# A change to a kernel

A Trainium2 kernel in raw Bass. Each change is traced through the code before it is run; then its result is given, and at the end why.

## The inputs

From the reference program:

~~~python
D_MODEL = 1024
BATCH = 1
SEQ = 1024
DEPTH = 1
HEAD_DIM = 64
SB_HEADS = 8
SB_WIDTH = SB_HEADS * HEAD_DIM
CONV_GROUPS = 4
CONV_WIDTH_CH = CONV_GROUPS * HEAD_DIM
MEM_HEADS = 4
MEM_WIDTH = MEM_HEADS * HEAD_DIM
MIX_WIDTH = SB_WIDTH + CONV_WIDTH_CH + MEM_WIDTH
N_MEM = 256
CONV_K = 3
SB_BLOCK = 128
EPS = 1e-6
SPLIT_POINTS = [
    SB_WIDTH,
    2 * SB_WIDTH,
    3 * SB_WIDTH,
    3 * SB_WIDTH + CONV_WIDTH_CH,
    3 * SB_WIDTH + 2 * CONV_WIDTH_CH,
    3 * SB_WIDTH + 3 * CONV_WIDTH_CH,
    3 * SB_WIDTH + 3 * CONV_WIDTH_CH + MEM_WIDTH,
]
PROJ_WIDTH = 3 * SB_WIDTH + 3 * CONV_WIDTH_CH + MEM_WIDTH + MIX_WIDTH
_first_inputs = first_inputs
_narrow_inputs = first_inputs
GRID_W = 64
CTX_LEN = 256
N_Q_HEADS = 8
N_KV_HEADS = 2
Q_GROUP = N_Q_HEADS // N_KV_HEADS
ATT_Q_W = N_Q_HEADS * HEAD_DIM
ATT_KV_W = N_KV_HEADS * HEAD_DIM
Q_BLOCK = 128
ROPE_THETA = 10000.0
ROPE_AXIS_DIM = HEAD_DIM // 2
HY_W = D_MODEL // 4
HY_ORDER = 2
HY_SHORT = 3
def setup_inputs(seed=0):
    out = dict(first_inputs(seed))
    for name, value in second_inputs(seed + 1).items():
        if name != "x":
            out[name + "_2"] = value
    for name, value in third_inputs(seed + 2).items():
        if name != "x":
            out[name + "_3"] = value
    return out
def setup_inputs(seed=0):
    import zlib
    import numpy as np
    out = dict(_drawn_inputs(seed))
    spreads = {}
    factors = {'ctx_2': 8.0,
     'c_ctx_2': 4.371,
     'norm1_g_2': 7.047,
     'norm2_g_2': 7.163,
     'q_gain_2': 8.0,
     'k_gain_2': 8.0,
     'hy_short_b_2': 8.0,
     'hy_f_b1_2': 7.163,
     'hy_f_b2_2': 6.294,
     'hy_f_freq_2': 8.0}
    for name, (base, spread) in spreads.items():
        noise = np.random.default_rng([zlib.crc32(name.encode()), seed]).standard_normal(out[name].shape)
        drawn = base * np.exp(spread * noise) if base else spread * noise
        out[name] = jnp.asarray(drawn.astype(out[name].dtype))
    for name, factor in factors.items():
        out[name] = (out[name] * factor).astype(out[name].dtype)
    return out
~~~

## The kernel

This version passes the check below. Parts that the changes do not touch are left out, as marked.

~~~python
from contextlib import ExitStack
import numpy as np
import concourse.bass as bass
from concourse import mybir
from concourse.bass import ds
F32 = mybir.dt.float32
I32 = mybir.dt.int32
U32 = mybir.dt.uint32
ALU = mybir.AluOpType
ACT = mybir.ActivationFunctionType
AX = mybir.AxisListType
P = 128
T = 1024
HALF = 512
D = 1024
KD = D // P
# ... lines 17 to 32 left out
    def sb(self, name, shape, dt=F32):
        return self.ctx.enter_context(self.nc.sbuf_tensor(f"{self.name}_{name}", shape, dt))
    def ps(self, name, shape):
        return self.ctx.enter_context(self.nc.psum_tensor(f"{self.name}_{name}", shape, F32))
    def sem(self, name):
        self.sems.append(self.nc.alloc_semaphore(f"{self.name}_{name}"))
        return self.sems[-1]
    def block(self):
        return self.ctx.enter_context(self.nc.Block())
# ... lines 42 to 56 left out
    rest = [(n // 2, n % 2, min(P, n_cols - n * P)) for n in range(2 * full_pairs, n_tiles)]
# ... lines 58 to 77 left out
        block = ph.block()
# ... lines 79 to 193 left out
def stream_gemm_phase(nc, name, w_dram, act_dram, out_dram):
    KC, N = act_dram.shape[0] // P, w_dram.shape[1]
    NT = N // P
# ... lines 197 to 204 left out
        loaded = [ph.sem(f"loaded{r}") for r in range(RING)]
        hi_ready, w_lo_ready = ph.sem("hi_ready"), ph.sem("w_lo_ready")
        x_lo_ready = [ph.sem(f"x_lo_ready{h}") for h in range(2)]
        summed, copied, stored = ph.sem("summed"), ph.sem("copied"), ph.sem("stored")
        block = ph.block()
# ... lines 210 to 238 left out
        def _(pool):
            for c in range(KC):
                r, s = c % RING, c % 2
                pool.wait_ge(hi_ready, 2 * c + 2)
                nc.gpsimd.tensor_tensor(x_part[s][1][:, HALF:T], x_sb[r][:, HALF:T], x_part[s][0][:, HALF:T].bitcast(F32),
                                        ALU.subtract).then_inc(x_lo_ready[1], 1)
# ... lines 245 to 258 left out
        def _(act):
            act.wait_ge(summed, KC)
            for n in range(NT):
                for h in range(2):
                    nc.scalar.activation(out_sb[n][:, h * HALF:(h + 1) * HALF], acc[n][h][:, :], ACT.Copy).then_inc(copied, 1)
def transpose_phase(nc, name, ident, src_dram, dst, tokens):
    KC = src_dram.shape[1] // P
# ... lines 266 to 268 left out
        rows = [ph.sb(f"rows{s}", [P, KC * P]) for s in range(2)]
# ... lines 270 to 273 left out
        block = ph.block()
        @block.sync
        def _(sp):
            def load(i, s):
                sp.dma_start(rows[s][:, :], src_dram[ds((i * 2 + s) * P, P), :]).then_inc(rows_loaded[s], 16)
            for s in range(2):
                load(0, s)
            if pairs > 1:
                with sp.Fori(1, pairs) as i:
                    for s in range(2):
                        sp.wait_ge(turned_ready[s], i * NB)
                        load(i, s)
# ... lines 286 to 297 left out
        def _(dve):
            for s in range(2):
                dve.sem_inc(copied[s], NB)
            with dve.Fori(0, pairs) as i:
                for s in range(2):
                    for b in range(NB):
                        dve.wait_ge(turned_ready[s], i * NB + (b + 1))
                        nc.vector.tensor_copy(dst[:, 4 * b:4 * b + 4, ds((i * 2 + s) * P, P)],
                                              turned[s][b][:, :, :]).then_inc(copied[s], 1)
def norm_phase(nc, name, sum_matrix, src, dst, groups, g_vecs, tokens=T, scale_cols=None, shift_cols=None, src_dram=None,
               store_dram=None, eps=EPS, bound=ALU.add):
    chunks = [c for g, _ in groups for c in g]
    KC = len(chunks)
    SQUARES = 4
    halves = [(h, min(HALF, tokens - h)) for h in range(0, tokens, HALF)]
    with Phase(nc, name) as ph:
# ... lines 314 to 321 left out
        ln_ready, inv_ready, scaled, shifted = ph.sem("ln_ready"), ph.sem("inv_ready"), ph.sem("scaled"), ph.sem("shifted")
        stored = ph.sem("stored")
        block = ph.block()
# ... lines 325 to 397 left out
        def _(dve):
# ... lines 399 to 407 left out
            def finish(k):
# ... lines 409 to 412 left out
                for c in groups[g][0]:
                    if g_vecs:
                        nc.vector.scalar_tensor_tensor(out=dst[:, c, t0:t0 + tn], in0=src[:, c, t0:t0 + tn], scalar=gain[:, c:c + 1],
                                                       in1=inv[k % 2][:, 0:tn], op0=ALU.mult, op1=ALU.mult).then_inc(scaled, 1)
                    else:
                        nc.vector.tensor_tensor(dst[:, c, t0:t0 + tn], src[:, c, t0:t0 + tn], inv[k % 2][:, 0:tn],
                                                ALU.mult).then_inc(scaled, 1)
# ... lines 420 to 430 left out
def load_columns(eng, dst, vec, sem):
    eng.dma_start(dst, vec.rearrange("(c p) -> p c", p=P), allow_slow_non_contiguous=True).then_inc(sem, 16)
def attend_phase(nc, name, ident, n_heads, parts, v_src, out_dram, out_row0, dv, nk, scale, causal_mask=None):
    NQ, NB = T // P, nk // P
    TILES = 2 * NQ
# ... lines 436 to 438 left out
    def blocks(i):
        return i + 1 if causal_mask is not None else NB
    with Phase(nc, name) as ph:
# ... lines 442 to 449 left out
            vT_sb, v_sb = vT_sb * 2, v_sb * 2
        probs = [ph.sb(f"probs{b}", [P, nk]) for b in range(2)]
        probsT = [ph.sb(f"probsT{b}", [P, NB, P]) for b in range(2)]
        out_sb = [ph.sb(f"out{s}", [P, T]) for s in range(2)]
# ... lines 454 to 460 stand in the diff
        v_turned, v_ready = ph.sem("v_turned"), ph.sem("v_ready")
        scores_ready, top_ready, neg_ready = ph.sem("scores_ready"), ph.sem("top_ready"), ph.sem("neg_ready")
        probs_ready, inv_ready, divided = ph.sem("probs_ready"), ph.sem("inv_ready"), ph.sem("divided")
        turned_ready, turned_copied, o_ready = ph.sem("turned_ready"), ph.sem("turned_copied"), ph.sem("o_ready")
        o_copied, stored = ph.sem("o_copied"), [ph.sem(f"stored{s}") for s in range(2)]
        zeroed = ph.sem("zeroed")
        v_turns = [0] if v_one else [0, NQ - 1]
        block = ph.block()
# ... lines 469 to 471 left out
        def _(sp):
# ... lines 473 to 481 left out
            if pairs > 1:
                with sp.Fori(1, pairs) as pair:
                    sp.wait_ge(scores_ready, pair * TILES)
# ... lines 485 to 487 left out
        def _(pe):
            if any(narrow):
                pe.wait_ge(zeroed, 2 * sum(narrow))
            with pe.Fori(0, pairs) as pair:
                def score(j):
# ... lines 493 to 495 left out
                            pe.wait_ge(loaded[x], pair * (16 * NL) + 16 * NL)
                    if i == 0 and (s == 0 or not v_one):
                        if s == 1:
                            pe.wait_ge(turned_copied, pair * TILES + (j - 1))
# ... lines 500 to 518 stand in the diff
                    s, i = tiles[j]
                    pe.wait_ge(divided, pair * TILES + (j + 1))
                    if j >= 1:
                        pe.wait_ge(turned_copied, pair * TILES + j)
                    if j in v_turns:
                        pe.wait_ge(v_ready, pair * len(v_turns) + (v_turns.index(j) + 1))
                    for b in range(blocks(i)):
                        tr = nc.tensor.transpose(turned[:, b, :], probs[j % 2][:, b * P:(b + 1) * P], ident[:, :])
                    tr.then_inc(turned_ready, 1)
                def product(j):
                    s, i = tiles[j]
                    pe.wait_ge(turned_copied, pair * TILES + (j + 1))
                    if i % 4 == 0 and j >= 8:
                        pe.wait_ge(o_copied, pair * 4 + (j // 4 - 1))
                    for b in range(blocks(i)):
                        mm = nc.tensor.matmul(o_ps[i // 4][0:dv, (i % 4) * P:(i % 4 + 1) * P], v_sb[s][:, b, v0(s):v0(s) + dv],
                                              probsT[j % 2][:, b, :], start=(b == 0), stop=(b == blocks(i) - 1))
                    mm.then_inc(o_ready, 1)
                for j in range(TILES + 2):
                    if j < TILES:
                        score(j)
                    if 1 <= j <= TILES:
# ... lines 541 to 545 left out
        def _(dve):
            with dve.Fori(0, pairs) as pair:
                def inverse(j):
                    dve.wait_ge(probs_ready, pair * TILES + (j + 1))
                    nc.vector.reciprocal(inv[j % 2][:, :], total[j % 2][:, :]).then_inc(inv_ready, 1)
                def maximum(j):
                    s, i = tiles[j]
                    if i == 0 and (s == 0 or not v_one):
# ... lines 554 to 560 stand in the diff
                    s, i = tiles[j]
                    dve.wait_ge(turned_ready, pair * TILES + (j + 1))
                    if j >= 2:
                        dve.wait_ge(o_ready, pair * TILES + (j - 1))
                    nc.vector.tensor_copy(probsT[j % 2][:, 0:blocks(i), :], turned[:, 0:blocks(i), :]).then_inc(turned_copied, 1)
                for j in range(TILES + 1):
                    if j >= 1:
                        inverse(j - 1)
                    if j < TILES:
# ... lines 570 to 573 left out
        def _(act):
            for s in range(2):
                act.sem_inc(stored[s], 16)
            with act.Fori(0, pairs) as pair:
                def leave(g):
                    s, h = g // 2, g % 2
                    act.wait_ge(o_ready, pair * TILES + 4 * (g + 1))
# ... lines 581 to 585 left out
                        act.dma_start(out_dram[ds((pair * 2 + s) * dv + out_row0, dv), :], out_sb[s][0:dv, :]).then_inc(stored[s], 16)
                for j in range(TILES + 2):
                    if j < TILES:
                        act.wait_ge(neg_ready, pair * TILES + (j + 1))
# ... lines 590 to 596 stand in the diff
                                             scale=inv[j % 2][:, :]).then_inc(divided, 1)
                    if j >= 5 and (j - 5) % 4 == 0:
                        leave((j - 5) // 4)
            for s in range(2):
                act.wait_ge(stored[s], 16 * pairs + 16)
        @block.gpsimd
        def _(pool):
            for n in range(len(parts)):
                if narrow[n]:
                    for s in range(2):
                        h = 64 * (1 - s)
                        nc.gpsimd.memset(q_sb[s][n][h:h + 64, :], 0.0).then_inc(zeroed, 1)
def stick_phase(nc, name, ident, strict, neg_future, neg_upper, neg_ones, qT, kT, vT, out_dram, n_heads):
# ... lines 610 to 614 left out
    def col0(j):
# ... lines 616 to 623 left out
    with Phase(nc, name) as ph:
# ... lines 625 to 637 left out
        zeroed, loaded, scaled = ph.sem("zeroed"), ph.sem("loaded"), ph.sem("scaled")
# ... lines 639 to 642 left out
        o_copied, stored = ph.sem("o_copied"), [ph.sem(f"stored{s}") for s in range(2)]
        block = ph.block()
# ... lines 645 to 794 left out
        loaded = ph.sem("loaded")
        block = ph.block()
        @block.sync
        def _(sp):
            for dst, src in pairs:
                sp.dma_start(dst, src).then_inc(loaded, 16)
            sp.wait_ge(loaded, 16 * len(pairs))
def short_conv_phase(nc, name, n_pairs, src, gate_before, gate_after, w, b, left, out):
    n_chunks = 2 * n_pairs
    with Phase(nc, name) as ph:
        taps, bias = ph.sb("taps", [P, n_chunks, 3]), ph.sb("bias", [P, n_chunks])
        z = [ph.sb(f"z{s}", [P, T + 2]) for s in range(2)]
        before = [ph.sb(f"before{s}", [P, T]) for s in range(2)]
        after = [ph.sb(f"after{s}", [P, T]) for s in range(2)]
        acc = [ph.sb(f"acc{s}", [P, T]) for s in range(2)]
        coef_loaded, padded = ph.sem("coef_loaded"), ph.sem("padded")
        loaded, used = [ph.sem(f"loaded{s}") for s in range(2)], [ph.sem(f"used{s}") for s in range(2)]
        stored, done = [ph.sem(f"stored{s}") for s in range(2)], ph.sem("done")
        block = ph.block()
# ... lines 814 to 835 left out
        def _(dve):
            for s in range(2):
                if left:
                    nc.vector.memset(z[s][:, 0:left], 0.0).then_inc(padded, 1)
                if left < 2:
                    nc.vector.memset(z[s][:, left + T:], 0.0).then_inc(padded, 1)
            dve.wait_ge(padded, 2 * ((left > 0) + (left < 2)))
# ... lines 843 to 845 left out
            with dve.Fori(0, n_pairs) as i:
                for s in range(2):
# ... lines 848 to 858 left out
                    link(nc.vector.tensor_scalar(acc[s][:, :], z[s][:, 0:T], tap(0), bias[:, ds(i * 2 + s, 1)],
# ... lines 860 to 865 left out
                    dve.sem_inc(used[s], 1)
        @block.scalar
        def _(act):
            with act.Fori(0, n_pairs) as i:
                for s in range(2):
                    act.wait_ge(used[s], i + 1)
# ... lines 872 to 907 stand in the diff
    steps = [(n, c, h) for n, c in enumerate(chunks) for h in range(2)]
    with Phase(nc, name) as ph:
        moved = [ph.ps(f"moved{b}", [P, HALF]) for b in range(2)]
        sin_part = [ph.sb(f"sin_part{b}", [P, HALF]) for b in range(2)]
        cos_part = [ph.sb(f"cos_part{b}", [P, HALF]) for b in range(2)]
        out = [ph.sb(f"out{n}", [P, T]) for n in range(len(chunks))]
        moved_ready, parts_ready, out_ready, stored = ph.sem("moved_ready"), ph.sem("parts_ready"), ph.sem("out_ready"), ph.sem("stored")
        block = ph.block()
        @block.tensor
        def _(pe):
            for j, (n, c, h) in enumerate(steps):
                if j >= 2:
                    pe.wait_ge(parts_ready, 2 * (j - 1))
                nc.tensor.matmul(moved[j % 2][:, :], rot[:, :], src[:, c, h * HALF:(h + 1) * HALF], start=True,
                                 stop=True).then_inc(moved_ready, 1)
        @block.vector
        def _(dve):
            for j, (n, c, h) in enumerate(steps):
                t = slice(h * HALF, (h + 1) * HALF)
                if j >= 2:
                    dve.wait_ge(out_ready, j - 1)
                nc.vector.tensor_tensor(cos_part[j % 2][:, :], src[:, c, t], cos[:, t], ALU.mult).then_inc(parts_ready, 1)
# ... lines 930 to 934 left out
        def _(sp):
            for n in range(len(chunks)):
                sp.wait_ge(out_ready, 2 * n + 2)
                rows = dst_rows[n]
                sp.dma_start(rows, out[n][0:rows.shape[0], :]).then_inc(stored, 16)
            sp.wait_ge(stored, 16 * len(chunks))
def mod_phase(nc, name, ident, c_rows, w_mod, b_mod, cols):
    N = w_mod.shape[1]
    n_pairs = N // HALF // 2
    w_view = w_mod.rearrange("(c p) n -> p c n", p=P)
    with Phase(nc, name) as ph:
        cond, sig, silu = ph.sb("cond", [P, KD, 2]), ph.sb("sig", [P, KD, 2]), ph.sb("silu", [P, KD, 2])
        w_sb = [ph.sb(f"w{s}", [P, KD, HALF]) for s in range(2)]
        bias = [ph.sb(f"bias{s}", [2, HALF]) for s in range(2)]
        rows = [ph.sb(f"rows{s}", [2, HALF]) for s in range(2)]
        acc = [ph.ps(f"acc{s}", [2, HALF]) for s in range(2)]
        turned = [ph.ps(f"turned{s}", [P, 4, 2]) for s in range(2)]
        cond_loaded, sig_ready, silu_ready = ph.sem("cond_loaded"), ph.sem("sig_ready"), ph.sem("silu_ready")
        loaded, acc_ready = [ph.sem(f"loaded{s}") for s in range(2)], [ph.sem(f"acc_ready{s}") for s in range(2)]
        rows_ready, turned_ready = [ph.sem(f"rows_ready{s}") for s in range(2)], [ph.sem(f"turned_ready{s}") for s in range(2)]
        cols_ready = [ph.sem(f"cols_ready{s}") for s in range(2)]
        block = ph.block()
# ... lines 957 to 972 left out
        def _(act):
            act.wait_ge(cond_loaded, 32)
            nc.scalar.activation(sig[:, :, :], cond[:, :, :], ACT.Sigmoid).then_inc(sig_ready, 1)
        @block.tensor
        def _(pe):
            pe.wait_ge(silu_ready, 1)
            with pe.Fori(0, n_pairs) as i:
                for s in range(2):
                    pe.wait_ge(loaded[s], i * 48 + 48)
                    pe.wait_ge(cols_ready[s], i + 1)
                    for c in range(KD):
                        mm = nc.tensor.matmul(acc[s][:, :], silu[:, c, :], w_sb[s][:, c, :], start=(c == 0), stop=(c == KD - 1))
# ... lines 985 to 1009 left out
    for _ in range(2):
# ... lines 1011 to 1027 left out
def filter_phase(nc, name, ones, featsT, w1, b1, w2, b2, w3, freq, decay, decay_back, even, odd, inv_norm):
    F, E = w1.shape[1], w1.shape[0]
    NT = T // P
    with Phase(nc, name) as ph:
# ... lines 1032 to 1042 left out
        loaded, pre_ready, done, hidden_ready = ph.sem("loaded"), ph.sem("pre_ready"), ph.sem("done"), ph.sem("hidden_ready")
        decay_loaded, taps_ready = [ph.sem(f"decay_loaded{s}") for s in range(2)], ph.sem("taps_ready")
        filt_ready, size_ready, summed, pair_ready = ph.sem("filt_ready"), ph.sem("size_ready"), ph.sem("summed"), ph.sem("pair_ready")
        block = ph.block()
# ... lines 1047 to 1082 left out
        def _(dve):
# ... lines 1084 to 1093 left out
            for i in range(NT):
# ... lines 1095 to 1103 left out
                nc.vector.tensor_tensor(odd[:, i, :], filt[i % 2][0][:, :], filt[i % 2][1][:, :], ALU.subtract).then_inc(pair_ready, 1)
# ... lines 1105 to 1119 left out
def spectrum_phase(nc, name, z_dram, h_dram, col0, inv_norm, y_dram):
    C = z_dram.shape[1]
    K = T // P
    with Phase(nc, name) as ph:
        z = [ph.sb(f"z{d}", [P, K, C]) for d in range(2)]
# ... lines 1125 to 1138 stand in the diff
            sp.wait_ge(stored, 32)
# ... lines 1140 to 1150 stand in the diff
            tt(y[0][:, :, :], prod[0][:, :, :], prod[1][:, :, :], ALU.subtract).then_inc(ready, 1)
            dve.wait_ge(ready, 1)
            tt(prod[0][:, :, :], z[0][:, :, :], f[1][:, :, :], ALU.mult).then_inc(prods, 1)
            tt(prod[1][:, :, :], z[1][:, :, :], f[0][:, :, :], ALU.mult).then_inc(prods, 1)
            dve.wait_ge(prods, 4)
            tt(y[1][:, :, :], prod[0][:, :, :], prod[1][:, :, :], ALU.add).then_inc(ready, 1)
def skip_gate_phase(nc, name, y_rows, z_rows, g_rows, d_vec, out_rows, chunks=2):
    with Phase(nc, name) as ph:
        y, z, g = ph.sb("y", [P, chunks, T]), ph.sb("z", [P, chunks, T]), ph.sb("g", [P, chunks, T])
        dcol = ph.sb("dcol", [P, chunks])
        loaded, summed, ready, stored = ph.sem("loaded"), ph.sem("summed"), ph.sem("ready"), ph.sem("stored")
        block = ph.block()
        @block.sync
        def _(sp):
            for dst, src in ((y, y_rows), (z, z_rows), (g, g_rows)):
                sp.dma_start(dst[:, :, :], src.rearrange("(c p) t -> p c t", p=P)).then_inc(loaded, 16)
            load_columns(sp, dcol[:, :], d_vec, loaded)
            sp.wait_ge(ready, chunks)
            sp.dma_start(out_rows.rearrange("(c p) t -> p c t", p=P), y[:, :, :]).then_inc(stored, 16)
            sp.wait_ge(stored, 16)
        @block.vector
        def _(dve):
            dve.wait_ge(loaded, 64)
            for c in range(chunks):
                nc.vector.scalar_tensor_tensor(out=y[:, c, :], in0=z[:, c, :], scalar=dcol[:, c:c + 1], in1=y[:, c, :],
                                               op0=ALU.mult, op1=ALU.add).then_inc(summed, 1)
            for c in range(chunks):
                dve.wait_ge(summed, c + 1)
                nc.vector.tensor_tensor(y[:, c, :], y[:, c, :], g[:, c, :], ALU.mult).then_inc(ready, 1)
def merge_phase(nc, name, branches, w_dram, gates, dst):
    KC = D // P
    spans, at = [], 0
    for rows in branches:
        spans.append((at, at + rows.shape[0] // P))
        at = spans[-1][1]
    NBR = len(branches)
    w_view = w_dram.rearrange("(c p) n -> p c n", p=P)
    n_pairs = KC // 2
    with Phase(nc, name) as ph:
        acts = ph.sb("acts", [P, KC, T])
        w_sb = [ph.sb(f"w{s}", [P, KC, P]) for s in range(2)]
        gate = [ph.sb(f"gate{s}", [P, NBR, T]) for s in range(2)]
        acc = [[ph.ps(f"acc{b}{h}", [P, HALF]) for h in range(2)] for b in range(NBR)]
        prod = [ph.sb(f"prod{b}", [P, T]) for b in range(NBR)]
        acts_loaded, loaded = ph.sem("acts_loaded"), [ph.sem(f"loaded{s}") for s in range(2)]
        gate_ready = [ph.sem(f"gate_ready{s}") for s in range(2)]
        acc_ready, prods, summed, tile_done = ph.sem("acc_ready"), ph.sem("prods"), ph.sem("summed"), ph.sem("tile_done")
        block = ph.block()
# ... lines 1199 to 1213 left out
        def _(act):
            with act.Fori(0, n_pairs) as i:
                for s in range(2):
                    act.wait_ge(loaded[s], i * (16 * (NBR + 1)) + 16 * (NBR + 1))
                    nc.scalar.activation(gate[s][:, :, :], gate[s][:, :, :], ACT.Sigmoid).then_inc(gate_ready[s], 1)
        @block.tensor
        def _(pe):
            pe.wait_ge(acts_loaded, 16 * NBR)
            with pe.Fori(0, n_pairs) as i:
                for s in range(2):
                    pe.wait_ge(loaded[s], i * (16 * (NBR + 1)) + 16 * (NBR + 1))
                    for b, (c0, c1) in enumerate(spans):
                        for h in range(2):
                            pe.wait_ge(prods, (i * 2 + s) * (2 * NBR) + (2 * b + h + 1))
                            for c in range(c0, c1):
                                mm = nc.tensor.matmul(acc[b][h][:, :], w_sb[s][:, c, :], acts[:, c, h * HALF:(h + 1) * HALF],
# ... lines 1230 to 1252 left out
def route_phase(nc, name, ident, iota_row, iota_col, hT, w_router, h_dram, token_of_slot, weight_of_slot):
    NT, E = T // P, N_EXPERTS
    with Phase(nc, name) as ph:
        w_sb = ph.sb("w", [P, KD, E])
        top, total, inv = ph.sb("top", [P, NT]), ph.sb("total", [P, NT]), ph.sb("inv", [P, NT])
# ... lines 1258 to 1266 left out
        slot_ready, slotT_ready, stored = ph.sem("slot_ready"), ph.sem("slotT_ready"), [ph.sem(f"stored{b}") for b in range(2)]
# ... lines 1268 to 1276 left out
        block = ph.block()
        @block.sync
        def _(sp):
            sp.dma_start(w_sb[:, :, :], w_router.rearrange("(c p) e -> p c e", p=P)).then_inc(w_loaded, 16)
            for t in range(NT):
                sp.wait_ge(turned_copied, 2 * t + 2)
                sp.dma_start(h_dram[t * P:(t + 1) * P, :], h_rows[t % 2][:, :]).then_inc(stored[t % 2], 16)
            for b in range(2):
                sp.wait_ge(stored[b], 16 * (NT // 2))
# ... lines 1286 to 1371 left out
def expert_phase(nc, name, ident, h_dram, token_of_slot, weight_of_slot, w_gate, w_up, w_down, sums_dram):
    E, NT = N_EXPERTS, T // P
# ... lines 1374 to 1380 left out
        rows = ph.sb("rows", [P, D])
        xg_hi, xg_lo = ph.sb("xg_hi", [P, KD, P], F32R), ph.sb("xg_lo", [P, KD, P], F32R)
        sig = [ph.sb(f"sig{b}", [P, HALF]) for b in range(2)]
# ... lines 1384 to 1391 left out
        loaded = [ph.sem(f"loaded{r}") for r in range(RING)]
# ... lines 1393 to 1397 left out
        sig_ready, prod_ready, act_ready, turned_ready = (ph.sem("sig_ready"), ph.sem("prod_ready"), ph.sem("act_ready"),
                                                          ph.sem("turned_ready"))
        act_hi_ready, actT_ready, y_free, y_ready = (ph.sem("act_hi_ready"), ph.sem("actT_ready"), ph.sem("y_free"),
                                                     ph.sem("y_ready"))
        block = ph.block()
# ... lines 1403 to 1612 left out
def add_turned_phase(nc, name, ident, src_dram, gain, x):
    NT = T // P
    with Phase(nc, name) as ph:
        rows = [ph.sb(f"rows{s}", [P, D]) for s in range(2)]
        turned = [[ph.ps(f"turned{s}{b}", [P, 4, P]) for b in range(2)] for s in range(2)]
        loaded = [ph.sem(f"loaded{s}") for s in range(2)]
        turned_ready, added = ph.sem("turned_ready"), ph.sem("added")
        block = ph.block()
        @block.sync
        def _(sp):
            for t in range(NT):
                if t >= 2:
                    sp.wait_ge(turned_ready, 2 * (t - 1))
                sp.dma_start(rows[t % 2][:, :], src_dram[t * P:(t + 1) * P, :]).then_inc(loaded[t % 2], 16)
# ... lines 1627 to 1638 left out
        def _(dve):
            for t in range(NT):
                for f in range(KD):
                    dve.wait_ge(turned_ready, 2 * t + f // 4 + 1)
                    out = x[:, f, t * P:(t + 1) * P]
                    nc.vector.scalar_tensor_tensor(out=out, in0=turned[t % 2][f // 4][:, f % 4, :], scalar=gain[:, f:f + 1],
                                                   in1=out, op0=ALU.mult, op1=ALU.add).then_inc(added, 1)
def angle_phase(nc, name, positions, freq_col, cos, sin):
    with Phase(nc, name) as ph:
        pos = ph.sb("pos", [P, T], I32)
        posf, turns, freq = ph.sb("posf", [P, T]), ph.sb("turns", [P, T]), ph.sb("freq", [P, 1])
        loaded, done, ready = ph.sem("loaded"), ph.sem("done"), ph.sem("ready")
        block = ph.block()
        @block.sync
        def _(sp):
            sp.dma_start(pos[:, :], positions.to_broadcast([P, T])).then_inc(loaded, 16)
            sp.dma_start(freq[:, :], freq_col).then_inc(loaded, 16)
# ... lines 1656 to 1666 left out
        @block.scalar
        def _(act):
            for n, out in enumerate((sin, cos)):
                act.wait_ge(done, 3 + 7 * (n + 1))
# ... lines 1671 to 1722 stand in the diff
NCH = T // CHUNK
def lora_phase(nc, name, x_rows, w_in_a, w_in_b, bias_a, bias_b, sig_a, sig_b):
    with Phase(nc, name) as ph:
        x = ph.sb("x", [P, T])
        w = [ph.sb(f"w{n}", [P, RW]) for n in range(2)]
        bias = [ph.sb(f"bias{n}", [P, RC]) for n in range(2)]
        acc = [ph.ps(f"acc{b}", [P, HALF]) for b in range(4)]
        zeroed, loaded, x_ready, acc_ready, out_ready = (ph.sem("zeroed"), ph.sem("loaded"), ph.sem("x_ready"), ph.sem("acc_ready"),
                                                         ph.sem("out_ready"))
        block = ph.block()
        steps = [(n, c, h) for n in range(2) for c in range(RC) for h in range(2)]
        @block.sync
        def _(sp):
            sp.dma_start(x[:, :], x_rows).then_inc(loaded, 16)
            for n, (src, b) in enumerate(((w_in_a, bias_a), (w_in_b, bias_b))):
                sp.dma_start(w[n][64 * n:64 * n + 64, :], src).then_inc(loaded, 16)
                load_columns(sp, bias[n][:, :], b, loaded)
        @block.vector
        def _(dve):
            for n in range(2):
                nc.vector.memset(w[n][64 - 64 * n:128 - 64 * n, :], 0.0).then_inc(zeroed, 1)
        @block.scalar
        def _(act):
            act.wait_ge(loaded, 16 * 5)
            nc.scalar.activation(x[0:64, :], x[0:64, :], ACT.Tanh).then_inc(x_ready, 1)
            for j, (n, c, h) in enumerate(steps):
                act.wait_ge(acc_ready, j + 1)
                nc.scalar.activation((sig_a, sig_b)[n][:, c, h * HALF:(h + 1) * HALF], acc[j % 4][:, :], ACT.Sigmoid,
                                     bias=bias[n][:, c:c + 1]).then_inc(out_ready, 1)
        @block.tensor
        def _(pe):
            pe.wait_ge(x_ready, 1)
            pe.wait_ge(zeroed, 2)
            for j, (n, c, h) in enumerate(steps):
                if j >= 4:
                    pe.wait_ge(out_ready, j - 3)
                nc.tensor.matmul(acc[j % 4][:, :], w[n][:, c * P:(c + 1) * P], x[:, h * HALF:(h + 1) * HALF], start=True,
                                 stop=True).then_inc(acc_ready, 1)
def scale_rows_phase(nc, name, rows, vec, dst):
    C = len(rows)
    with Phase(nc, name) as ph:
        col = ph.sb("col", [P, C])
        loaded, ready = ph.sem("loaded"), ph.sem("ready")
        block = ph.block()
        @block.sync
        def _(sp):
            load_columns(sp, col[:, :], vec, loaded)
            for c in range(C):
                sp.dma_start(dst[:, c, :], rows[c]).then_inc(loaded, 16)
        @block.vector
        def _(dve):
            dve.wait_ge(loaded, 16 * (C + 1))
            for c in range(C):
                nc.vector.tensor_scalar(dst[:, c, :], dst[:, c, :], col[:, c:c + 1], None, ALU.mult).then_inc(ready, 1)
# ... lines 1777 to 1787 left out
        loaded = [ph.sem(f"loaded{s}") for s in range(2)]
        logs_ready, exps_ready, rk_ready, sums_ready = ph.sem("logs_ready"), ph.sem("exps_ready"), ph.sem("rk_ready"), ph.sem("sums_ready")
        out_ready, chunk_done, stored = ph.sem("out_ready"), ph.sem("chunk_done"), ph.sem("stored")
        block = ph.block()
        @block.sync
        def _(sp):
            for n, vec in enumerate((k_a, r_k)):
                load_columns(sp, cols[:, n, :], vec, cols_loaded)
            for c in range(RC):
                if c >= 2:
                    sp.wait_ge(chunk_done, c - 1)
                for n, dst in enumerate((r, k, v)):
                    sp.dma_start(dst[c % 2][:, :], ps_rows(n * RC + c)).then_inc(loaded[c % 2], 16)
# ... lines 1801 to 1853 left out
        def _(pe):
            for c in range(RC):
                pe.wait_ge(rk_ready, c + 1)
                if c:
                    pe.wait_ge(chunk_done, c)
                for h in range(2):
                    nc.tensor.matmul(sums[h][:, :], block_ones[:, :], k[c % 2][:, h * HALF:(h + 1) * HALF], start=True,
                                     stop=True).then_inc(sums_ready, 1)
# ... lines 1862 to 1887 left out
        loaded = [[ph.sem(f"loaded{g}{s}") for s in range(2)] for g in range(2)]
# ... lines 1889 to 1895 left out
        stored = [ph.sem(f"stored{s}") for s in range(2)]
        block = ph.block()
# ... lines 1898 to 2063 left out
    C = len(rows)
# ... lines 2065 to 2067 left out
        loaded, sums_ready, ready = ph.sem("loaded"), ph.sem("sums_ready"), ph.sem("ready")
        block = ph.block()
        @block.sync
        def _(sp):
            for c in range(C):
                sp.dma_start(dst[:, c, :], rows[c]).then_inc(loaded, 16)
        @block.tensor
        def _(pe):
            pe.wait_ge(loaded, 16 * C)
            for j, (c, h) in enumerate(steps):
                if j >= 2:
                    pe.wait_ge(ready, j - 1)
                nc.tensor.matmul(sums[j % 2][:, :], block_ones[:, :], dst[:, c, h * HALF:(h + 1) * HALF], start=True,
                                 stop=True).then_inc(sums_ready, 1)
        @block.vector
        def _(dve):
            dve.wait_ge(loaded, 16 * C)
            for j, (c, h) in enumerate(steps):
                part = dst[:, c, h * HALF:(h + 1) * HALF]
                dve.wait_ge(sums_ready, j + 1)
                nc.vector.scalar_tensor_tensor(out=part, in0=sums[j % 2][:, :], scalar=-1.0 / 64, in1=part, op0=ALU.mult,
                                               op1=ALU.add).then_inc(ready, 1)
# ... lines 2090 to 2092 left out
        block = ph.block()
        @block.vector
        def _(dve):
            for c in range(dst.shape[1]):
                nc.vector.tensor_tensor(dst[:, c, :], dst[:, c, :], other[:, c, :], ALU.add).then_inc(done, 1)
# ... lines 2098 to 2101 left out
        rows = [ph.sb(f"rows{b}", [P, D]) for b in range(2)]
        turned_ready, copied, stored = ph.sem("turned_ready"), ph.sem("copied"), [ph.sem(f"stored{b}") for b in range(2)]
        block = ph.block()
        @block.tensor
        def _(pe):
            for g in range(groups):
                t, f0 = g // 2, 4 * (g % 2)
                if g >= 4:
                    pe.wait_ge(copied, g - 3)
                for b in range(4):
                    tr = nc.tensor.transpose(turned[g % 4][:, b, :], x[:, f0 + b, t * P:(t + 1) * P], ident[:, :])
                tr.then_inc(turned_ready, 1)
        @block.vector
        def _(dve):
            for g in range(groups):
                t, f0 = g // 2, 4 * (g % 2)
                if t >= 2:
                    dve.wait_ge(stored[t % 2], 16 * (t // 2))
                dve.wait_ge(turned_ready, g + 1)
                nc.vector.tensor_copy(rows[t % 2][:, f0 * P:(f0 + 4) * P].rearrange("p (b n) -> p b n", b=4),
                                      turned[g % 4][:, :, :]).then_inc(copied, 1)
        @block.sync
        def _(sp):
            for t in range(T // P):
                sp.wait_ge(copied, 2 * t + 2)
                sp.dma_start(out_dram[t * P:(t + 1) * P, :], rows[t % 2][:, :]).then_inc(stored[t % 2], 16)
            for b in range(2):
                sp.wait_ge(stored[b], 16 * (T // P // 2))
# ... lines 2130 to 2155 left out
    ident, ones = C["ident"], C["ones"]
# ... lines 2157 to 2184 left out
    ident, ones, block_ones = C["ident"], C["ones"], C["block_ones"]
# ... lines 2186 to 2245 left out
    ident, ones, W = C["ident"], C["ones"], 256
# ... lines 2247 to 2271 left out
    ident, ones, block_ones = C["ident"], C["ones"], C["block_ones"]
# ... lines 2273 to 2282 left out
        ps = scratch("shifted3", 3 * 512 + P)
# ... lines 2284 to 2298 left out
            loaded = l.sem("loaded")
            block = l.block()
            @block.sync
            def _(sp):
                load_columns(sp, ln_bias[:, :], A["rw_ln_b_3"][0], loaded)
                sp.wait_ge(loaded, 16)
# ... lines 2305 to 2317 left out
    ident, ones = C["ident"], C["ones"]
# ... lines 2319 to 2345 left out
        C = {n: squares[:, j, :] for j, n in enumerate(SQUARE_CONSTANTS)}
# ... lines 2347 to 2371 left out
    odd = np.pi * (2 * t[None, :] + 1) * t[:, None] / (2 * T)
# ... lines 2373 to 2386 left out
    ph = np.outer(t, t) % T * (2 * np.pi / T)
# ... lines 2388 to 2403 left out
~~~

## The check

Each version is built for the chip and then run in the instruction-level simulator with its race detector on. The run must end, and the outputs must be finite and agree with the reference within bounds. A version can fail by a data race, a semaphore race, a deadlock, NaN or inf, wrong values, a read of memory that it has not written, or a refusal by the build. The simulator fills memory that was never written with NaN and refuses most reads of bytes that still belong to an earlier tile. The race detector takes semaphore waits and drains, with what follows from them, as order. Queue order serves between TensorE's matmuls and transposes, except in the row-tile case below; on another engine it does not order a compute instruction's write after an earlier compute instruction's read, whatever the distance. It also counts as data races, when nothing orders them, two engines on one PSUM bank and 32-partition quadrant, reads included; two matmuls from different row tiles of one tiling mode into one bank and quadrant; and two Pool instructions in which different Q7 cores both read or both write the same 16 partitions, the cores being counted from each operand's start partition. A wait on an engine's compute instruction covers its earlier compute instructions. Most reads of SBUF or PSUM bytes last written under another tensor's name are refused, padding included.

## Change 1, to the kernel above

~~~diff
--- before.py
+++ after.py
@@ -454,7 +454,8 @@
         top, neg_top = [ph.sb(f"top{b}", [P, 1]) for b in range(2)], [ph.sb(f"neg_top{b}", [P, 1]) for b in range(2)]
         total, inv = [ph.sb(f"total{b}", [P, 1]) for b in range(2)], [ph.sb(f"inv{b}", [P, 1]) for b in range(2)]
         NSB = -(-nk // HALF)
-        scores = ph.ps("scores", [P, NSB * HALF])
+        SB = 2 if 3 * NSB + 2 <= 8 else 1
+        scores = [ph.ps(f"scores{b}", [P, NSB * HALF]) for b in range(SB)]
         turned = ph.ps("turned", [P, NSB * 4, P])
         o_ps = [ph.ps(f"o{h}", [P, HALF]) for h in range(2)]
         loaded = [ph.sem(f"loaded{s}") for s in range(2)]
@@ -500,19 +501,19 @@
                         for b in range(NB):
                             tr = nc.tensor.transpose(turned[:, b, :], vT_sb[s][:, b * P:(b + 1) * P], ident[:, :])
                         tr.then_inc(v_turned, 1)
-                    if j >= 1:
-                        pe.wait_ge(probs_ready, pair * TILES + j)
+                    if j >= SB:
+                        pe.wait_ge(probs_ready, pair * TILES + (j - SB + 1))
                     nb = blocks(i)
                     for b0 in range(0, nb, 4):
                         bn = min(4, nb - b0)
                         diagonal = causal_mask is not None and b0 + bn == nb
                         for n in range(len(parts)):
-                            mm = nc.tensor.matmul(scores[:, b0 * P:(b0 + bn) * P],
+                            mm = nc.tensor.matmul(scores[j % SB][:, b0 * P:(b0 + bn) * P],
                                                   q_sb[s][n][:, i * P:(i + 1) * P],
                                                   k_sb[s][n][:, b0 * P:(b0 + bn) * P],
                                                   start=(n == 0), stop=(n == len(parts) - 1 and not diagonal))
                         if diagonal:
-                            mm = nc.tensor.matmul(scores[:, (nb - 1) * P:nb * P], ident[:, :], causal_mask[:, :],
+                            mm = nc.tensor.matmul(scores[j % SB][:, (nb - 1) * P:nb * P], ident[:, :], causal_mask[:, :],
                                                   start=False, stop=True)
                     mm.then_inc(scores_ready, 1)
                 def turn(j):
@@ -554,7 +555,7 @@
                         dve.wait_ge(v_turned, pair * len(v_turns) + (s + 1))
                         nc.vector.tensor_copy(v_sb[s][:, :, :], turned[:, 0:NB, :]).then_inc(v_ready, 1)
                     dve.wait_ge(scores_ready, pair * TILES + (j + 1))
-                    nc.vector.reduce_max(top[j % 2][:, :], scores[:, 0:blocks(i) * P], AX.X).then_inc(top_ready, 1)
+                    nc.vector.reduce_max(top[j % 2][:, :], scores[j % SB][:, 0:blocks(i) * P], AX.X).then_inc(top_ready, 1)
                     dve.wait_ge(top_ready, pair * TILES + (j + 1))
                     nc.vector.tensor_scalar(neg_top[j % 2][:, :], top[j % 2][:, :], -scale, None, ALU.mult).then_inc(neg_ready, 1)
                 def copy(j):
@@ -590,7 +591,7 @@
                         if j >= 2:
                             act.wait_ge(turned_ready, pair * TILES + (j - 1))
                         n = blocks(tiles[j][1]) * P
-                        nc.scalar.activation(probs[j % 2][:, 0:n], scores[:, 0:n], ACT.Exp, bias=neg_top[j % 2][:, :],
+                        nc.scalar.activation(probs[j % 2][:, 0:n], scores[j % SB][:, 0:n], ACT.Exp, bias=neg_top[j % 2][:, :],
                                              scale=scale, accum_out=total[j % 2][:, :]).then_inc(probs_ready, 1)
                         act.wait_ge(inv_ready, pair * TILES + (j + 1))
                         nc.scalar.activation(probs[j % 2][:, 0:n], probs[j % 2][:, 0:n], ACT.Copy,
@@ -872,36 +873,37 @@
                     act.dma_start(out(i * 2 + s), acc[s][:, :]).then_inc(stored[s], 16)
             for s in range(2):
                 act.wait_ge(stored[s], 16 * n_pairs + 16)
-def gate_phase(nc, name, y, gate_rows, n_pairs=KD // 2):
-    with Phase(nc, name) as ph:
-        gate = [ph.sb(f"gate{s}", [P, T]) for s in range(2)]
-        sig = [ph.sb(f"sig{s}", [P, T]) for s in range(2)]
-        loaded, sig_ready = [ph.sem(f"loaded{s}") for s in range(2)], [ph.sem(f"sig_ready{s}") for s in range(2)]
-        silu, used = ph.sem("silu"), [ph.sem(f"used{s}") for s in range(2)]
-        block = ph.block()
-        @block.sync
-        def _(sp):
-            for s in range(2):
+def gate_phase(nc, name, y, gate_rows, n_chunks=KD):
+    SLOTS = 4
+    with Phase(nc, name) as ph:
+        gate = [ph.sb(f"gate{s}", [P, T]) for s in range(SLOTS)]
+        sig = [ph.sb(f"sig{s}", [P, T]) for s in range(SLOTS)]
+        loaded, sig_ready = [ph.sem(f"loaded{s}") for s in range(SLOTS)], [ph.sem(f"sig_ready{s}") for s in range(SLOTS)]
+        silu, used = ph.sem("silu"), [ph.sem(f"used{s}") for s in range(SLOTS)]
+        block = ph.block()
+        @block.sync
+        def _(sp):
+            for s in range(SLOTS):
                 sp.dma_start(gate[s][:, :], gate_rows(s)).then_inc(loaded[s], 16)
-            with sp.Fori(1, n_pairs) as i:
-                for s in range(2):
+            with sp.Fori(1, n_chunks // SLOTS) as i:
+                for s in range(SLOTS):
                     sp.wait_ge(used[s], i)
-                    sp.dma_start(gate[s][:, :], gate_rows(i * 2 + s)).then_inc(loaded[s], 16)
+                    sp.dma_start(gate[s][:, :], gate_rows(i * SLOTS + s)).then_inc(loaded[s], 16)
         @block.scalar
         def _(act):
-            with act.Fori(0, n_pairs) as i:
-                for s in range(2):
+            with act.Fori(0, n_chunks // SLOTS) as i:
+                for s in range(SLOTS):
                     act.wait_ge(loaded[s], i * 16 + 16)
                     nc.scalar.activation(sig[s][:, :], gate[s][:, :], ACT.Sigmoid).then_inc(sig_ready[s], 1)
         @block.vector
         def _(dve):
-            with dve.Fori(0, n_pairs) as i:
-                for s in range(2):
+            with dve.Fori(0, n_chunks // SLOTS) as i:
+                for s in range(SLOTS):
                     dve.wait_ge(sig_ready[s], i + 1)
                     nc.vector.tensor_tensor(gate[s][:, :], gate[s][:, :], sig[s][:, :], ALU.mult).then_inc(silu, 1)
-                for s in range(2):
-                    rows = y[:, ds(i * 2 + s, 1), :]
-                    dve.wait_ge(silu, i * 2 + (s + 1))
+                for s in range(SLOTS):
+                    rows = y[:, ds(i * SLOTS + s, 1), :]
+                    dve.wait_ge(silu, i * SLOTS + (s + 1))
                     nc.vector.tensor_tensor(rows, rows, gate[s][:, :].rearrange("p (o t) -> p o t", o=1),
                                             ALU.mult).then_inc(used[s], 1)
 def rope_phase(nc, name, rot, src, chunks, cos, sin, dst_rows):
@@ -1125,14 +1127,17 @@
         f = [ph.sb(f"f{d}", [P, K, C]) for d in range(2)]
         prod = [ph.sb(f"prod{d}", [P, K, C]) for d in range(2)]
         y = [ph.sb(f"y{d}", [P, K, C]) for d in range(2)]
-        loaded, scaled, prods, ready, stored = ph.sem("loaded"), ph.sem("scaled"), ph.sem("prods"), ph.sem("ready"), ph.sem("stored")
+        loaded = [ph.sem(f"loaded{n}") for n in range(4)]
+        scaled, prods, ready, stored = ph.sem("scaled"), ph.sem("prods"), ph.sem("ready"), ph.sem("stored")
         block = ph.block()
         @block.sync
         def _(sp):
             for d in range(2):
                 rows = slice(d * T, (d + 1) * T)
-                sp.dma_start(f[d][:, :, :], h_dram[rows, col0:col0 + C].rearrange("(c p) n -> p c n", p=P)).then_inc(loaded, 16)
-                sp.dma_start(z[d][:, :, :], z_dram[rows, :].rearrange("(c p) n -> p c n", p=P)).then_inc(loaded, 16)
+                sp.dma_start(f[d][:, :, :], h_dram[rows, col0:col0 + C].rearrange("(c p) n -> p c n", p=P)).then_inc(loaded[d], 16)
+            for d in range(2):
+                rows = slice(d * T, (d + 1) * T)
+                sp.dma_start(z[d][:, :, :], z_dram[rows, :].rearrange("(c p) n -> p c n", p=P)).then_inc(loaded[2 + d], 16)
             for d in range(2):
                 sp.wait_ge(ready, d + 1)
                 sp.dma_start(y_dram[d * T:(d + 1) * T, :].rearrange("(c p) n -> p c n", p=P), y[d][:, :, :]).then_inc(stored, 16)
@@ -1140,11 +1145,13 @@
         @block.vector
         def _(dve):
             tt = nc.vector.tensor_tensor
-            dve.wait_ge(loaded, 64)
             for d in range(2):
+                dve.wait_ge(loaded[d], 16)
                 for c in range(K):
                     tt(f[d][:, c, :], f[d][:, c, :], inv_norm[:, col0:col0 + C], ALU.mult).then_inc(scaled, 1)
             dve.wait_ge(scaled, 2 * K)
+            for d in range(2):
+                dve.wait_ge(loaded[2 + d], 16)
             tt(prod[0][:, :, :], z[0][:, :, :], f[0][:, :, :], ALU.mult).then_inc(prods, 1)
             tt(prod[1][:, :, :], z[1][:, :, :], f[1][:, :, :], ALU.mult).then_inc(prods, 1)
             dve.wait_ge(prods, 2)
@@ -1671,52 +1678,53 @@
                 nc.scalar.activation(out[:, :], out[:, :], ACT.Sin).then_inc(ready, 1)
             act.wait_ge(ready, 2)
 def token_shift_phase(nc, name, n_chunks, src, mu, out):
-    n_pairs, odd = n_chunks // 2, n_chunks % 2
+    SLOTS = 4
+    n_turns, rest = n_chunks // SLOTS, n_chunks % SLOTS
     with Phase(nc, name) as ph:
         mix = ph.sb("mix", [P, n_chunks])
-        p = [ph.sb(f"p{s}", [P, T + 1]) for s in range(2)]
-        diff = [ph.sb(f"diff{s}", [P, T]) for s in range(2)]
+        p = [ph.sb(f"p{s}", [P, T + 1]) for s in range(SLOTS)]
+        diff = [ph.sb(f"diff{s}", [P, T]) for s in range(SLOTS)]
         mix_loaded, padded = ph.sem("mix_loaded"), ph.sem("padded")
-        loaded, diff_ready = [ph.sem(f"loaded{s}") for s in range(2)], [ph.sem(f"diff_ready{s}") for s in range(2)]
-        ready, stored = [ph.sem(f"ready{s}") for s in range(2)], [ph.sem(f"stored{s}") for s in range(2)]
+        loaded, diff_ready = [ph.sem(f"loaded{s}") for s in range(SLOTS)], [ph.sem(f"diff_ready{s}") for s in range(SLOTS)]
+        ready, stored = [ph.sem(f"ready{s}") for s in range(SLOTS)], [ph.sem(f"stored{s}") for s in range(SLOTS)]
         block = ph.block()
         def turns(eng, body):
-            with eng.Fori(0, n_pairs) as i:
-                for s in range(2):
+            with eng.Fori(0, n_turns) as i:
+                for s in range(SLOTS):
                     body(i, s)
-            if odd:
-                body(n_pairs, 0)
+            for s in range(rest):
+                body(n_turns, s)
         @block.sync
         def _(sp):
             load_columns(sp, mix[:, :], mu, mix_loaded)
             def load(i, s):
                 sp.wait_ge(ready[s], i + 1)
-                sp.dma_start(p[s][:, 1:], src(i * 2 + s)).then_inc(loaded[s], 16)
+                sp.dma_start(p[s][:, 1:], src(i * SLOTS + s)).then_inc(loaded[s], 16)
             turns(sp, load)
         @block.vector
         def _(dve):
-            for s in range(2):
+            for s in range(SLOTS):
                 nc.vector.memset(p[s][:, 0:1], 0.0).then_inc(padded, 1)
                 dve.sem_inc(ready[s], 1)
                 dve.sem_inc(stored[s], 16)
-            dve.wait_ge(padded, 2)
+            dve.wait_ge(padded, SLOTS)
             dve.wait_ge(mix_loaded, 16)
             def body(i, s):
                 dve.wait_ge(loaded[s], i * 16 + 16)
                 dve.wait_ge(stored[s], i * 16 + 16)
                 nc.vector.tensor_tensor(diff[s][:, :], p[s][:, 0:T], p[s][:, 1:], ALU.subtract).then_inc(diff_ready[s], 1)
                 dve.wait_ge(diff_ready[s], i + 1)
-                nc.vector.scalar_tensor_tensor(out=diff[s][:, :], in0=diff[s][:, :], scalar=mix[:, ds(i * 2 + s, 1)],
+                nc.vector.scalar_tensor_tensor(out=diff[s][:, :], in0=diff[s][:, :], scalar=mix[:, ds(i * SLOTS + s, 1)],
                                                in1=p[s][:, 1:], op0=ALU.mult, op1=ALU.add).then_inc(ready[s], 1)
             turns(dve, body)
         @block.scalar
         def _(act):
             def store(i, s):
                 act.wait_ge(ready[s], i + 2)
-                act.dma_start(out(i * 2 + s), diff[s][:, :]).then_inc(stored[s], 16)
+                act.dma_start(out(i * SLOTS + s), diff[s][:, :]).then_inc(stored[s], 16)
             turns(act, store)
-            for s in range(2):
-                act.wait_ge(stored[s], 16 * (n_pairs + 1) + 16 * (odd and s == 0))
+            for s in range(SLOTS):
+                act.wait_ge(stored[s], 16 * (n_turns + 1) + 16 * (s < rest))
 RW = 512
 RC = RW // P
 CHUNK = 64
~~~

### Trace

1. Hunks in order.
   - attend_phase setup: `scores` becomes a list of `SB` PSUM tensors of `NSB` banks each.
   - PE score: the reuse wait moves from `j` to `j - SB + 1`, and the matmuls target `scores[j % SB]`.
   - DVE `reduce_max` and ACT `Exp` read `scores[j % SB]`.
   - gate_phase: 2 slots become 4, and parameter `n_pairs` becomes `n_chunks=KD`.
   - spectrum_phase: one `loaded` becomes four; both f loads go before both z loads.
   - token_shift_phase: 2 slots become 4, with `rest` trailing bodies.

2. PSUM room. A score slot takes NSB banks, `turned` takes NSB (`NSB * 4 * 128` fp32) and `o_ps` takes two.
   - nk=256: NSB=1, 3+2=5, SB=2.
   - nk=1024: NSB=2, 6+2=8, SB=2, all eight banks.
   - nk=1280: NSB=3, 11 > 8, SB=1, using 3+3+2=8.
   
   The Trainium skill gives 8 banks of 2 KiB per partition. Every shape here is a whole number of banks, so no two tensors share one. Lines 442 to 449 are left out, and another PSUM tensor there cannot be excluded, though at NSB=3 the passing version would already leave it no room.

3. Score reuse with SB=2 and TILES=16.
   - j=0 and j=1 carry no wait.
   - j=2 waits `probs_ready` ≥ pair·16+1, which is exp(0), the last reader of slot 0.
   - j=9 waits for pair·16+8, exp(7), slot 1.
   - j=15 waits for pair·16+14, exp(13), slot 1.
   
   Is `reduce_max(j-2)` also finished? Exp waits `neg_ready`, and the tensor_scalar behind that count waits `top_ready` for the same tile. The DVE read therefore precedes the exp.

4. Can j=0 or j=1 of the next pair overwrite slots that exp(14) and exp(15) still read? `turn(15)` runs on PE in the earlier pair at loop index 16 and executes `pe.wait_ge(divided, pair * TILES + (j + 1))`, that is 16 more than the pair's base. ACT issues exp(15) before that divide, and the wait covers earlier ACT instructions. Sixteen is even, so slot parity carries over. Both slots are free.

5. Did the removed stricter wait protect anything else?
   - `neg_top[j % 2]`: written by maximum(j), read by exp(j-2). DVE runs inverse(j-1) first, which waits for exp(j-1).
   - `top`: same chain, since exp(j-1) follows the neg_top work on tile j-2.
   - `inv[j % 2]`: inverse(j) waits for exp(j), which ACT issues after divide(j-2).
   - `total[j % 2]`: exp(j) comes after ACT's `inv_ready` wait for tile j-2.
   - `probs[j % 2]`: exp(j) has its own `turned_ready` ≥ pair·16+j-1.
   
   None of these leaned on the PE wait.

6. `turned` and the v transposes. At j=8 (s=1) PE waits `turned_copied` ≥ pair·16+7, which is copy(6); PE has issued turn(6) and not yet turn(7). Turn(7) then waits `v_ready` through `v_turns` = [0, 7]. At j=0 of a later pair, product(15) has already waited for copy(15). With `v_one` only j=0 applies. The earlier score matmul does not touch these banks.

7. Bank conflicts among engines. PE may write slot 1 while DVE or ACT reads slot 0, and these are different banks by step 2. Within a slot the chain is matmul, `scores_ready`, reduce_max, `neg_ready`, exp, `probs_ready`, matmul. For the accumulation, `start=(n == 0)` clears bits in the bank of its own four-block group, and the causal matmul with `start=False` adds in the last block of that same bank and slot. For SB=1 the wait is `j >= 1` against `pair * TILES + j`, the former line exactly.

8. `o_ps` and a possible hang. Does product(0) of the next pair outrun leave(2), which reads `o_ps[0]`? Product(0) needs copy(0), hence turn(0), hence divide(0), which ACT issues after leave(3) at its index 17. It is ordered. For progress, leave(0) at ACT index 5 needs product(3), which PE issues at index 5 after score(5); score(5) now needs only exp(3). Each PE wait is weaker than before, so no cycle is added.

9. gate_phase. With n_chunks=8 there are two trips. SP preloads slots 0..3, then at i=1 waits `used[s]` ≥ 1 and loads chunk 4+s. ACT at i=1 waits `loaded[s]` ≥ 32. Could it overwrite `sig[s]` before DVE reads it? The load came after `used[s]`, whose instruction follows the silu product on DVE. The second DVE loop waits `silu` ≥ 4i+s+1: 1..4, then 5..8, matching four increments a trip. Rows i·4+s cover 0..7 once. A renamed keyword or a passed count would matter only at the call sites, which are left out; the default covers KD chunks.

10. spectrum_phase. Each of the four DMAs has its own semaphore with target 16. Is z read early? The z waits on `loaded[2]` and `loaded[3]` stand before the first `prod`, and the in-place f scaling waits on `loaded[d]`. `scaled` reaches 2K=16, as waited. The y stores still follow `ready`. No read precedes its load.

11. token_shift_phase. The visible scratch of 3·512+128 rows suggests 13 chunks: n_turns=3, rest=1, last index 3·4+0=12.
    - Slot 0: loads wait `ready` 1, 2, 3, 4. Increments are one seed plus one per body. The store at i=3 waits for 5, reached by the fourth body.
    - `stored[0]`: 16 seed + 4·16 = 80, and the final wait is 16·4+16 = 80. Slots 1..3: 16+48 = 64, the wait 64.
    - The `padded` target of 4 equals four memsets.
    
    Is `p[s]` reloaded while still read? The `ready` increment sits on the instruction that reads it last. Is `diff[s]` overwritten during its store? The DVE wait on `stored` ≥ 16i+16 covers the previous store. The column-0 memset and the load of `1:` are disjoint.

12. Space. gate_phase grows by 16 KiB per partition and token_shift by about 16.4 KiB. The resident tensors lie in omitted lines, so no total can be formed; each phase's own tensors stay near 32 KiB against about 208 usable. Semaphores grow by 6 to 8 a phase, by 3 in spectrum. Operand kinds and engines are unchanged.

13. Forecast: no certain fault appears. The riskiest new access is the unwaited j=1 matmul into `scores[1]` at the start of a pair, closed by `pe.wait_ge(divided, pair * TILES + (j + 1))` in the previous pair's last turn. What remains is the unseen callers and residents. The version is expected to pass.

Verdict before the run: it passes the check (chance of passing: 88 in 100).

### Result

The version passed the check.

## Why change 1 passed

A near version failed with a data race:

~~~text
RaceCondition: Single-core race (core 0)
READ(b1_gate_gate0) without proper synchronization with prior op WRITE(b1_gate_gate0) which is DVE instruction #472, but this READ is only synchronized with DVE instructions through #471.
Prior Instruction I-3128 : DVE TensorTensor wait:S[b1_gate_sig_ready0]>=R[DVE_tmp_3125] out=[dt.float32@b1_gate_gate0_set:[[1024, 128], [1, 1024]]] in=[dt.float32@b1_gate_gate0_set:[[1024, 128], [1, 1024]], dt.float32@b1_gate_sig0_set:[[1024, 128], [1, 1024]]] op=AluOpType.mult  update:S[b1_gate_silu]++1
[cut]
~~~

From that version to this one:

~~~diff
--- before.py
+++ after.py
@@ -904,5 +904,5 @@
                 for s in range(SLOTS):
                     rows = y[:, ds(i * SLOTS + s, 1), :]
-                    dve.wait_ge(silu, i * 2 + (s + 1))
+                    dve.wait_ge(silu, i * SLOTS + (s + 1))
                     nc.vector.tensor_tensor(rows, rows, gate[s][:, :].rearrange("p (o t) -> p o t", o=1),
                                             ALU.mult).then_inc(used[s], 1)
~~~

The place easiest to break is the second loop of `gate_phase`, where DVE reads `gate[s]` that DVE's first loop has just overwritten. The semaphore `silu` counts one per product, so with four slots it gains four a trip. `dve.wait_ge(silu, i * SLOTS + (s + 1))` asks for 1 to 4 on trip 0 and 5 to 8 on trip 1, which names exactly the product being read.

The near version kept `i * 2 + (s + 1)`. Trip 0 is unchanged, but trip 1 asks only for 3 to 6; slot 0's wait for 3 is already met by trip 0's products. The message shows this: a read of `b1_gate_gate0` is ordered only through DVE #471, while its writer, a multiply that increments `b1_gate_silu`, is #472. Likely this is trip 1, slot 0; the message cut does not show the trip.

The rule comes from the message and from the Trainium skill's VectorE page, which says that the drain does not make a same-engine read-after-write safe. Elsewhere the `scores` reuse holds through `probs_ready` inside a pair and `divided` across pairs.

On a chip. No chip run of this version is shown, and a pass in the simulator leaves that open.

The trace in hindsight. The forecast was right. Step 9 decided it: it counted `silu` as 1..4 and 5..8 against four increments a trip, which is the very line the near version got wrong, though step 13 named the `scores[1]` matmul as the riskiest access. One false number, in step 12: "token_shift by about 16.4 KiB"; two more `p` slots and two more `diff` slots add 2·(1025+1024)·4 = 16,392 bytes, about 16.01 KiB. The result settles the doubts on unseen callers, resident space and other PSUM tensors in attend_phase. Steps 4 and 8 placed `turn` and `product` at loop indices whose lines are left out, and step 11 inferred 13 chunks from the scratch shape.

To carry over. When a loop goes from two slots to more, recount on the second trip every wait on a semaphore shared by all slots: its per-trip multiplier must equal the increments a trip makes, even between two instructions of VectorE.
